# A change to a kernel

A Trainium2 kernel in raw Bass. Each change is traced through the code before it is run; then its result is given, and at the end why.

## The inputs

From the reference program:

~~~python
D_MODEL = 1024
BATCH = 1
SEQ = 512
DEPTH = 2
N_MIXERS = 2
N_RET = (DEPTH + 1) // 2
N_S5 = DEPTH // 2
RET_HEADS = 4
RET_DK = D_MODEL // RET_HEADS
RET_DV = 2 * RET_DK
RET_QK = RET_HEADS * RET_DK
RET_V = RET_HEADS * RET_DV
RET_PROJ = 2 * RET_QK + 2 * RET_V
RET_CHUNK = 128
ROPE_BASE = 10000.0
S5_GROUP = 16
S5_GROUPS = D_MODEL // S5_GROUP
S5_STATE = 64
DT_MIN = 1e-3
DT_MAX = 1e-1
D_FF = 2816
CONV_W = 3
EPS = 1e-6
GRID_W = 64
CTX_LEN = 256
N_FOURIER_GROUPS = 4
FOURIER_GROUP_DIM = D_MODEL // 8
FOURIER_WIDTH = N_FOURIER_GROUPS * FOURIER_GROUP_DIM
N_SGU_HEADS = 4
SGU_HEAD_DIM = D_MODEL // 8
SGU_WIDTH = N_SGU_HEADS * SGU_HEAD_DIM
CHUNK = 128
EVEN_IN_WIDTH = FOURIER_WIDTH + 2 * SGU_WIDTH
EVEN_OUT_WIDTH = FOURIER_WIDTH + SGU_WIDTH
NA_HEADS = 16
NA_HEAD_DIM = D_MODEL // NA_HEADS
WIN_H = 8
WIN_W = 16
N_MOD = 6
NEG_INF = -1e30
N_EVEN = (DEPTH + 1) // 2
N_ODD = DEPTH // 2
_drawn_inputs = setup_inputs
def setup_inputs(seed=0):
    out = dict(first_inputs(seed))
    for name, value in second_inputs(seed + 1).items():
        if name != "x":
            out[name + "_2"] = value
    return out
def setup_inputs(seed=0):
    import zlib
    import numpy as np
    out = dict(_drawn_inputs(seed))
    spreads = {}
    factors = {'s5_lam_re': 8.0,
     's5_c_im': 2.816,
     'ffn_conv_b': 5.138,
     'even_b_s_2': 3.402,
     'odd_q_g_2': 8.0,
     'odd_k_g_2': 8.0,
     'odd_rpb_2': 8.0,
     'ffn_conv_b_2': 8.0}
    for name, (base, spread) in spreads.items():
        noise = np.random.default_rng([zlib.crc32(name.encode()), seed]).standard_normal(out[name].shape)
        drawn = base * np.exp(spread * noise) if base else spread * noise
        out[name] = __import__('jax').numpy.asarray(drawn.astype(out[name].dtype))
    for name, factor in factors.items():
        out[name] = (out[name] * factor).astype(out[name].dtype)
    return out
~~~

## The kernel

This version passes the check below. Parts that the changes do not touch are left out, as marked.

~~~python
import math
from contextlib import ExitStack
import numpy as np
import concourse.bass as bass
from concourse import mybir
F = mybir.dt.float32
R = mybir.dt.float32r
B16 = mybir.dt.bfloat16
I32 = mybir.dt.int32
ALU = mybir.AluOpType
ACT = mybir.ActivationFunctionType
AX = mybir.AxisListType.X
P = 128
L = 512
# ... lines 15 to 41 left out
def ada_when(a):
    if a < 48:
        return 1 + (a - 16) * 3 // 2
    if a < 96:
# ... lines 46 to 52 stand in the diff
    SEQ.append(_a)
    WHEN.append(ada_when(_a))
    for _st, _at in (("ffn0", 44), ("s5", 84), ("ffn1", 106), ("evx", 130), ("ffn3", 191)):
        if _a == _at:
            SEQ += [(_st, _n) for _n in range(3)]
            WHEN += [WHEN[-1] + 3] * 3
ADA_AT = {}
# ... lines 60 to 66 stand in the diff
        return a // 48, i % 2, i // 2
    if i < 24:
        return a // 48, 2, i - 16
# ... lines 70 to 72 left out
class Signal:
# ... lines 74 to 77 left out
    def up(self, *names, by=1):
        self.n += by
        for name in names:
            self.at[name] = self.n
        return by
class Nothing:
    def then_inc(self, handle, by):
        return self
# ... lines 86 to 96 left out
    def wait_ge(self, signal, name):
        if self.e is not None:
            self.wait_own(signal, signal.at[name])
    def wait_own(self, signal, value):
        if self.e is not None and value > self.met.get(signal, 0):
            self.met[signal] = value
            self.e.wait_ge(signal.h, value)
# ... lines 104 to 107 left out
    def activation(self, out, in_, func, **k):
        return Nothing() if self.e is None else self.e.activation(out, in_, func, **k)
# ... lines 110 to 129 left out
    def dma_start(self, out, in_):
        return Nothing() if self.e is None else self.e.dma_start(out, in_)
# ... lines 132 to 143 left out
def build(nc, d):
    top = ExitStack()
    with top:
        n_tensors = [0]
        def sb(stack, name, shape, dt=F):
            n_tensors[0] += 1
            return stack.enter_context(nc.sbuf_tensor(f"{name}_{n_tensors[0]}", shape, dt))
        signals = []
        def sig(name):
            signals.append(Signal(top.enter_context(nc.semaphore(name))))
            return signals[-1]
        bk = [top.enter_context(nc.psum_tensor(f"bk{i}", [P, 512], F)) for i in range(8)]
        X = sb(top, "X", [P, 8, L])
# ... lines 157 to 160 left out
        HH = sb(top, "HH", [P, 8, L], R)
        with ExitStack() as sc:
            Yf = sb(sc, "Yf", [P, 8, L])
        HL = sb(top, "HL", [P, 8, L], R)
# ... lines 165 to 170 left out
        rest = sb(top, "rest", [P, 2, 1024], B16)
# ... lines 172 to 182 left out
        re, tb, f0, s5, f1, ev, ec, f2, c2, od, f3 = (Mem() for _ in range(11))
# ... lines 184 to 197 left out
        with ExitStack() as sc:
# ... lines 199 to 201 left out
            tb.ET, tb.CA = sb(sc, "ET", [P, 2, 4, 8, 16]), sb(sc, "CA", [P, 2, 4, 9, 16])
            tb.tp = sb(sc, "tp", [P, 4, 9, 16])
            tb.dd = sb(sc, "dd", [16, 2, 8, 16])
# ... lines 205 to 217 stand in the diff
        with ExitStack() as sc:
            CX = sb(sc, "CX", [P, 8, LC])
            with ExitStack() as s2:
# ... lines 221 to 236 left out
            with ExitStack() as s2:
# ... lines 238 to 243 left out
                od.BM = [rest[:, :, :].rearrange("p a b -> p (a b)").bitcast(F)[:, 0:896], cs[:, 2, 0:896]]
# ... lines 245 to 251 left out
        s5.tab += [t.rearrange("p (n a) l -> p n (a l)", n=2) for t in (HH[:, 4:8, :].bitcast(F), Yf[:, 4:8, :])]
# ... lines 253 to 259 left out
        E_d = nc.dram_tensor("E_d", (8, P, 1024), F, kind="Internal").ap()
        S_d = nc.dram_tensor("S_d", (len(LEADS), 1024), F, kind="Internal").ap()
        F_d = nc.dram_tensor("F_d", (P, 8, 1024), F, kind="Internal").ap()
        K_d = nc.dram_tensor("K_d", (16, 64, 240), F, kind="Internal").ap()
        M_d = nc.dram_tensor("M_d", (P, 64, 128), F, kind="Internal").ap()
        T_d = nc.dram_tensor("T_d", (P, 4, 1024), F, kind="Internal").ap()
        U_d = nc.dram_tensor("U_d", (1024, 8, 64), F, kind="Internal").ap()
        Y_d = nc.dram_tensor("Y_d", (1024, 8, 64), F, kind="Internal").ap()
        LEAD = {st: ((f1.gh, f1.gl) if st == "ffn1" else (f3.gh, f3.gl) if st == "ffn3" else (HH, HL)) + LEADS[st] for st in LEADS}
        def ret_halves(h):
            return (HH[:, 4:8, :], HL[:, 4:8, :]) if h == 3 else (re.oh, re.ol)
# ... lines 271 to 273 left out
        def lead_shift(st, m):
            n = 2 * list(LEADS).index(st) + m
# ... lines 276 to 282 left out
        def head_pair(who, m):
            if who == "q":
                return bk[[7, 5][m] if m < 2 else 6][:, :], od.Q[:, m % 2, :], wk[3 if m == 1 else 1][:, :], bk[7 if m == 0 else 6][:, 0:8], od.rq[:, m % 2, 0:8], od.Q[:, m % 2, :]
            if who == "k":
                return bk[7][:, :], wk[2][:, :], wk[3][:, :], bk[7][:, 0:8], od.rq[:, m % 2, 8:16], od.K[:, m % 2, :]
# ... lines 288 to 296 stand in the diff
        dve_wl, dve_evac, dve_half, dve_step = sig("dve_wl"), sig("dve_evac"), sig("dve_half"), sig("dve_step")
        dve_x, dve_mod = sig("dve_x"), sig("dve_mod")
        pool_step = sig("pool_step")
        in_raw = [sig(f"in_raw{i}") for i in range(NR)]
        in_ada, in_first, in_cond = [sig(f"in_ada{i}") for i in range(NA)], [sig(f"in_first{i}") for i in range(14)], [sig(f"in_cond{i}") for i in range(3)]
        in_pv, in_cst, in_x = sig("in_pv"), sig("in_cst"), [sig(f"in_x{i}") for i in range(2)]
        in_pos, in_bc, in_ctx = sig("in_pos"), sig("in_bc"), sig("in_ctx")
        in_decay = [sig(f"in_decay{i}") for i in range(2)]
        in_even, in_mask = [sig("in_evenx"), sig("in_evenc")], sig("in_mask")
# ... lines 306 to 314 stand in the diff
        def wait_mod(e, layer, part):
            e.wait_ge(dve_mod, (layer, part, 7))
        def ada_place(a):
# ... lines 318 to 320 left out
        def columns(o, i):
            return o.rearrange("p (b r c) -> p b r c", b=4, c=16), i.rearrange("p (r b c) -> p b r c", b=4, c=16)
        def pe_claim(e, b, freed):
            if b in e.bank:
                e.wait_ge(*e.bank[b])
            e.bank[b] = freed
# ... lines 327 to 335 left out
        def pe_gemm(e, name, n_out, nk, xh, xl, ready, t, banks, freed, fresh=False, first=0):
            m0 = first
            if fresh:
                m0 = first + 2
                u = e.unit + 1
                for m in range(2):
                    pe_claim(e, banks[first + m], freed(first + m))
# ... lines 343 to 357 left out
            for m in range(m0, n_out):
                b = banks[m % len(banks)]
                pe_claim(e, b, freed(m))
# ... lines 361 to 375 left out
        def pe_gemm_tok(e, name, n_tt, xh, xl, ready, banks, freed):
# ... lines 377 to 515 left out
        def pe_tables(e):
            for _ in range(15):
                yield True
            for bt in range(8):
                q0 = 4 * bt
                yield True
                for ri in range(2):
                    pe_claim(e, 5, (act_step, ("E", bt, ri)))
# ... lines 524 to 526 left out
                    i.then_inc(pe_side.h, pe_side.up(("E", bt, ri)))
                    yield True
                for hf in range(2):
                    b, rows = 5 - hf, slice(64 * hf, 64 * hf + 64)
                    pe_claim(e, b, (act_step, ("K", bt, hf)))
# ... lines 532 to 538 left out
        def pe_s5(e):
            def project(u):
                pe_gemm(e, ("u", u), 2, 8, lambda k: HH[:, k, :], lambda k: HL[:, k, :], pe_halves("s5"), L, [2 * (u % 2), 2 * (u % 2) + 1],
                        lambda m: (act_evac, ("u", 2 * u + m)), fresh=(u == 1))
            def states(qr):
                e.wait_ge(in_U[qr], "Ux")
                at, E = table("E", qr)
                for n in range(2):
                    e.wait_ge(in_tab[at + n], ("E", qr))
                for ri in range(2):
                    pe_claim(e, 4 + ri, (dve_evac, ("v", qr)))
                    for n in range(2):
                        for q in range(4):
                            for hf in range(2):
                                c0, c1 = ri * 512 + q * 128 + 64 * hf, 256 * n + 64 * q
                                i = e.matmul(bk[4 + ri][64 * hf:64 * hf + 64, c1:c1 + 64], E[:, n, c0:c0 + 64],
                                             s5.Ux[:, 16 * qr + 8 * n + 2 * q + hf, :], True, True)
                i.then_inc(pe_side.h, pe_side.up(("S", qr)))
            def past(qr):
                at, M = table("M", qr)
                for hf in range(2):
                    pe_claim(e, Y_BANK[qr] + hf, (act_evac, ("y", qr, hf)))
                for n in range(2):
                    e.wait_ge(in_tab[at + n], ("M", qr))
                    for gg in range(8):
                        c1 = 256 * n + 64 * (gg // 2)
                        i = e.matmul(bk[Y_BANK[qr] + gg % 2][:, c1:c1 + 64], M[:, n, gg * 128:gg * 128 + 128], s5.Ux[:, 16 * qr + 8 * n + gg, :], n == 0 and gg < 2, False)
                i.then_inc(pe_side.h, pe_side.up(("M", qr)))
            def out(qr):
                at, Ft = table("F", qr)
                e.wait_ge(dve_step, ("z", qr))
                for n in range(2):
                    e.wait_ge(in_tab[at + n], ("F", qr))
                    for q in range(4):
                        for ri in range(2):
                            for hf in range(2):
                                c0, c1, rows = (4 * ri + q) * 128, 256 * n + 64 * q, slice(64 * hf, 64 * hf + 64)
                                i = e.matmul(bk[Y_BANK[qr] + hf][:, c1:c1 + 64], Ft[rows, n, c0:c0 + 128], s5.z[rows, qr % 2, ri, 4 * n + q, :], False, n + ri == 2 and q == 3)
                                if n + ri == 2 and q == 3:
                                    i.then_inc(pe_side.h, pe_side.up(("F", qr, hf)))
            pe_lead(e, "s5", [("u", 0, m) for m in range(2)], lambda m: (act_evac, ("u", m)))
            project(1)
            project(2)
            project(3)
# ... lines 583 to 605 stand in the diff
                        ready(e, k)
                        c = slice(k * 128, k * 128 + 128)
                        e.matmul(bk[n][:, :], wh[(u + n) % NH][:, c], HH[:, k, :], k == 0, False)
                        e.matmul(bk[n][:, :], wh[(u + n) % NH][:, c], HL[:, k, :], False, False)
                        i = e.matmul(bk[n][:, :], wl[(u + n) % NH][:, c], HH[:, k, :], False, k == 7)
# ... lines 611 to 615 left out
            for m in range(1, 8):
                pe_gemm(e, ("glu", m), 2, 8, lambda k: HH[:, k, :], lambda k: HL[:, k, :], pe_halves("glu"), L,
                        [2 * (m % 2), 2 * (m % 2) + 1], freed(m), first=(m == 1))
        def pe_even(e, st, v, hh, hl, t):
# ... lines 620 to 629 left out
            def over_c(g):
                e.wait_ge(act_evac, (st, "fu", g))
                for tt in range(nt):
                    pe_claim(e, 4 + tt % 2, (act_evac, (st, "Ac", g, tt)))
                    e.matmul(bk[4 + tt % 2][:, 0:256], v.fT[:, g, tt * 128:tt * 128 + 128], v.dc[:, :], True, True
                             ).then_inc(pe_side.h, pe_side.up((st, "Ac", g, tt)))
            def over_l(g):
                pe_claim(e, g, (dve_evac, (st, "ob", g)))
# ... lines 638 to 647 left out
            for g in range(4):
                b = 4 + g % 2
                pe_claim(e, b, (dve_evac, (st, "ob", 4 + g)))
# ... lines 651 to 656 left out
        def pe_odd(e):
            xh, xl = lambda k: HH[:, k, :], lambda k: HL[:, k, :]
            x_ready, c_ready = pe_halves("odd"), pe_halves("odc")
# ... lines 660 to 776 left out
            def output(m, k):
# ... lines 778 to 787 left out
                if k == 7:
                    i.then_inc(pe_main.h, pe_main.up(("odd", "out", m), ("unit", u_out + m)))
# ... lines 790 to 882 left out
        def act_split(e):
# ... lines 884 to 888 left out
            e.activation(wh[u % NH][:, :], raw[u % NR][:, :], ACT.Copy).then_inc(act_wh.h, act_wh.up(u))
# ... lines 890 to 910 left out
        def act_ada_load(e, p):
            if p < len(SEQ):
                e.wait_ge(dve_mod, ("unit", p - NA))
# ... lines 914 to 922 left out
                e.dma_start(to, src).then_inc(s.h, s.up(p, by=16))
# ... lines 924 to 929 left out
        def act_square(e, st, src, j, t, after, direct=False):
# ... lines 931 to 938 left out
        def act_square_two(e, m):
            e.wait_ge(dve_x, ("ffn1", 1, m))
            for st, s, ring, gain in (("fin", ssq, wk[0:2], 1.0), ("evx", wk[4], wk[2:4], vec("fng", m))):
                if m >= 3:
                    e.wait_ge(pool_step, ("sq", st, m - 2))
                e.activation((ring[m % 2] if m else s)[:, :], X[:, m, :], ACT.Square, scale=gain).then_inc(act_step.h, act_step.up(("sq", st, m)))
        def act_lead(e, st, j):
# ... lines 946 to 951 left out
            e.activation(xh[:, j, :], X[:, j, :], ACT.Identity, scale=lead_scale(st, j)).then_inc(act_half.h, act_half.up(("l", st, j)))
        def act_first(e, st, names, evac):
# ... lines 954 to 963 left out
            for j in range(8):
# ... lines 965 to 967 left out
                e.activation(HH[:, j, :], wk[j % 4][:, :], ACT.Identity, bias=mod(ms, shift, j), scale=1.0).then_inc(act_half.h, act_half.up(("h", st, j)))
                if j in (3, 4):
                    m = j - 3
                    e.wait_ge(dve_step, ("fix", st, m))
                    e.wait_ge(dve_mod, ("lead", st, m))
# ... lines 973 to 986 left out
        def act_norm(e, st, t, ms, parts, dh, pace=1):
            for _ in range(pace - 1):
                yield True
            act_root(e, st, t)
            if st != "ret":
                wait_mod(e, LAYER_OF[ms], parts[0])
            yield True
            for j in range(8):
                e.wait_ge(dve_step, ("sc", st, j))
                e.activation(dh[:, j, :t], norm_ring(st, t)[j % 4], ACT.Identity, bias=mod(ms, parts[0], j), scale=1.0).then_inc(act_half.h, act_half.up(("h", st, j)))
                if j % 2:
                    for _ in range(pace):
                        yield True
        def act_halve(e, name, dst, src, after):
            for w in after:
                e.wait_ge(*w)
            e.activation(dst, src, ACT.Copy).then_inc(act_half.h, act_half.up(name))
        def act_ret(e):
            st = {}
            ra, rb, sqt, rstd = wk[0], wk[1], wk[2:4], wk[4]
            def project(h):
# ... lines 1008 to 1011 left out
                for tt in range(4):
# ... lines 1013 to 1015 left out
                    e.activation(re.vv[:, tt, :], bk[tt][:, :], ACT.Copy).then_inc(act_evac.h, act_evac.up(("v", h, tt)))
# ... lines 1017 to 1022 left out
            def attend(h):
                for j in range(4):
# ... lines 1025 to 1027 left out
                    e.activation(re.O[:, j, :], bk[j][:, :], ACT.Copy).then_inc(act_evac.h, act_evac.up(("o", h, j)))
# ... lines 1029 to 1085 left out
        def act_end(e, st, m, done):
            act_square(e, st, X, m, L, [(dve_x, done)])
            act_lead(e, st, m)
        def act_ffn(e, st, f, li, t, causal, nxt):
            for half in range(2):
                for jj in range(HALF):
# ... lines 1092 to 1111 left out
                    act_gemm(e, 2, 8, evac, fresh=(j == (st in LEAD)), soon=(st in ("ffn1", "ffn3")))
# ... lines 1113 to 1124 left out
        def act_tables(e):
# ... lines 1126 to 1134 left out
            for bt in range(8):
                yield True
                for ri in range(2):
                    e.wait_ge(pe_side, ("E", bt, ri))
                    if bt:
                        e.wait_ge(to_K[ri], bt - 1)
                    e.activation(tb.stg[:, ri, :], bk[5][:, :], ACT.Copy).then_inc(act_step.h, act_step.up(("E", bt, ri)))
                    yield True
                for hf in range(2):
                    e.wait_ge(pe_side, ("K", bt, hf))
                    e.wait_ge(to_E[hf], bt)
                    e.activation(tb.KT[hf], bk[5 - hf][0:16, :], ACT.Copy).then_inc(act_step.h, act_step.up(("K", bt, hf)))
                    yield True
# ... lines 1148 to 1159 stand in the diff
                    e.activation(s5.Yx[:, 16 * qr + hf:16 * qr + 16:2, :], bk[Y_BANK[qr] + hf][:, :].rearrange("p (g c) -> p g c", c=64), ACT.Copy
                                 ).then_inc(act_evac.h, act_evac.up(("y", qr, hf)))
            def halve(qr):
                for m in (2 * qr, 2 * qr + 1):
                    e.wait_ge(in_Y[qr], "Yf")
                    e.activation(s5.Yf[:, m, :], s5.Yf[:, m, :], ACT.Gelu_apprx_tanh).then_inc(act_step.h, act_step.up(("gelu", m)))
                    act_halve(e, ("h", "glu", m), HH[:, m, :], s5.Yf[:, m, :], [(act_step, ("gelu", m))])
# ... lines 1167 to 1197 left out
        def act_even(e, st, v, hh, t, nxt, src):
            nt = t // 128
            def evac(m):
                e.wait_ge(pe_main, (st, "fu", m))
                dst, f = (v.fT[:, m, :], ACT.Copy) if m < 4 else (v.U[:, m - 4, :], ACT.Gelu_apprx_tanh)
# ... lines 1203 to 1217 left out
            def over_c(g):
                for tt in range(nt):
# ... lines 1220 to 1224 left out
                    e.activation(v.Ac[:, g % 2, tt, :], bk[4 + tt % 2][:, 0:256], ACT.Copy).then_inc(act_evac.h, act_evac.up((st, "Ac", g, tt)))
# ... lines 1226 to 1234 left out
        def act_odd(e):
            def tile(who, m):
# ... lines 1237 to 1243 left out
                else:
# ... lines 1245 to 1247 left out
                    e.activation(to, bank, ACT.Copy).then_inc(act_step.h, act_step.up((who + "f", m)))
# ... lines 1249 to 1258 left out
            def values_of(hb, between):
# ... lines 1260 to 1262 left out
                for who, n, b0, dst in (("vt", 4, 0, od.Vt), ("vc", 2, 4, od.Vc)):
                    for tt in range(n):
                        e.wait_ge(pe_main, (who, hb, tt))
                        e.activation(dst[:, tt, hb * 512:hb * 512 + 512], bk[b0 + tt][:, :], ACT.Copy).then_inc(act_evac.h, act_evac.up((who, hb, tt)))
# ... lines 1267 to 1284 left out
            def turns(i):
# ... lines 1286 to 1288 left out
                e.activation(od.PT[i % 2][:, 0:512], bk[2 * (i % 2)][:, 0:512], ACT.Copy).then_inc(act_evac.h, act_evac.up(("pt", i)))
# ... lines 1290 to 1326 left out
            for m in range(3):
                enter(1 + m)
                act_end(e, "ffn3", m, ("odd", m))
                e.step()
            act_gemm(e, 8, 8, lambda m: act_end(e, "ffn3", m, ("odd", m)), first=3)
        def act_norm_ctx(e):
# ... lines 1333 to 1340 left out
            yield from act_norm(e, "evc", LC, 4, (0, 1), CH)
        def act_program(e):
# ... lines 1343 to 1346 left out
            for j in range(8):
                act_square(e, "ret", X, j, L, [(in_x[j // 4], "x")], direct=True)
            norm = act_norm(e, "ret", L, 0, (0, 1), HH)
# ... lines 1350 to 1360 left out
            act_ffn(e, "ffn0", f0, 0, L, True, ("s5", X))
            e.drain(tables)
            act_s5(e)
            act_ffn(e, "ffn1", f1, 1, L, True, ("evx", X))
            cn = act_norm_ctx(e)
            e.side.append(cn)
            act_even(e, "evx", ev, HH, L, "fx2", X)
            e.drain(cn)
            xn = act_norm(e, "fx2", L, 2, (3, 4), HH)
            e.side.append(xn)
            act_even(e, "evc", ec, CH, LC, "fc2", CX)
            e.drain(xn)
            cn = act_norm(e, "fc2", LC, 4, (3, 4), CH)
# ... lines 1374 to 1380 stand in the diff
            e.side.append(act_norm(e, "odc", LC, 5, (0, 1), od.CH))
            act_odd(e)
            act_ffn(e, "ffn3", f3, 3, L, False, None)
# ... lines 1384 to 1393 left out
        def dve_split(e):
# ... lines 1395 to 1397 left out
            e.tensor_tensor(wl[u % NH][:, :], raw[u % NR][:, :], wh[u % NH][:, :].bitcast(F), ALU.subtract).then_inc(dve_wl.h, dve_wl.up(u))
# ... lines 1399 to 1417 left out
        def dve_bias(e):
            for layer in range(4):
                for part in (1, 4):
                    b = vec(f"adab{layer}", 8 * part, 8)
                    if layer < 2:
                        e.tensor_scalar(b, b, 1.0, None, ALU.add).then_inc(dve_mod.h, dve_mod.up("bias"))
                    else:
                        gain = vec(("n1g" if part == 1 else "n2g") + str(layer - 2), 0, 8)
                        e.scalar_tensor_tensor(b, b, 1.0, gain, ALU.add, ALU.mult).then_inc(dve_mod.h, dve_mod.up("bias"))
        def dve_ada_unit(e, p):
# ... lines 1428 to 1434 left out
            e.wait_ge(dve_mod, "bias")
            for ms, ci in SETS[layer]:
                e.wait_ge(act_step, ("cond", ci))
                if dve_mod.n >= dve_mod.at.get("bias", 0) + 2:
                    e.wait_own(dve_mod, dve_mod.n - 1)
                gain = vec(("n1g" if part == 1 else "n2g") + str(layer - 2), j) if layer >= 2 and part in (1, 4) else 1.0
                e.tensor_tensor_reduce(rest[:, dve_mod.n % 2, :], r, cs[:, ci, :], gain, vec(f"adab{layer}", 8 * part + j),
                                       ALU.mult, ALU.add, mod(ms, part, j)).then_inc(dve_mod.h, dve_mod.up(("unit", p), (layer, part, j)))
        def dve_lead_unit(e, p, st, n):
# ... lines 1444 to 1449 left out
            e.wait_own(dve_mod, dve_mod.n - 1)
            e.tensor_tensor_reduce(rest[:, dve_mod.n % 2, :], r, row, 1.0, 0.0, ALU.mult, ALU.add, lead_shift(st, n - 1)
                                   ).then_inc(dve_mod.h, dve_mod.up(("unit", p), ("unit", p - n), ("lead", st, n - 1)))
# ... lines 1453 to 1468 left out
        def dve_first(e, st, names, evac):
            _, _, ms, (shift, _) = LEAD[st]
            def scaled(j):
                e.wait_ge(dve_step, ("rs", st))
                e.scalar_tensor_tensor(wk[j % 4][:, :], X[:, j, :], lead_scale(st, j), wk[4][:, :], ALU.mult, ALU.mult).then_inc(dve_step.h, dve_step.up(("sc", st, j)))
# ... lines 1474 to 1501 left out
        def dve_final(e):
# ... lines 1503 to 1507 left out
            for j in range(8):
                if j % 3 == 0:
                    yield True
                e.scalar_tensor_tensor(X[:, j, :], X[:, j, :], vec("fng", j), wk[3][:, :], ALU.mult, ALU.mult).then_inc(dve_x.h, dve_x.up(("fin", j)))
        def dve_norm(e, st, src, t, ms, parts, dh, dl, view=None, pace=1):
            for _ in range(pace - 1):
                yield True
            ring = norm_ring(st, t)
            def scaled(j):
                e.wait_ge(dve_step, ("rs", st))
                o, x, r = ring[j % 4], src[:, j, :t], wk[4][:, :t]
                if st == "ret":
                    e.wait_ge(dve_mod, (0, 1, j))
                if view is not None:
                    (ov, xv), (_, rv) = view(o, x), view(o, r)
                    e.tensor_tensor(ov, xv, rv, ALU.mult).then_inc(dve_step.h, dve_step.up())
                    e.wait_own(dve_step, dve_step.n)
                    e.tensor_scalar(o, o, mod(ms, parts[1], j), None, ALU.mult).then_inc(dve_step.h, dve_step.up(("sc", st, j)))
                    return
                e.scalar_tensor_tensor(o, x, mod(ms, parts[1], j), r, ALU.mult, ALU.mult).then_inc(dve_step.h, dve_step.up(("sc", st, j)))
            if st != "ret":
                wait_mod(e, LAYER_OF[ms], parts[1])
                wait_mod(e, LAYER_OF[ms], parts[0])
            dve_rs(e, st, t)
            scaled(0)
            if st == "ret":
                dve_split(e)
                dve_split(e)
            yield True
            for j in range(8):
                if j < 7:
                    if st == "ret" and j >= 2:
                        dve_ada_unit(e, 2 * j + 2)
                        dve_ada_unit(e, 2 * j + 3)
                    scaled(j + 1)
                if st == "ret" and j == 6:
                    dve_split(e)
                e.wait_ge(act_half, ("h", st, j))
                e.scalar_tensor_tensor(dl[:, j, :t], ring[j % 4], mod(ms, parts[0], j), dh[:, j, :t].bitcast(F), ALU.add, ALU.subtract
                                       ).then_inc(dve_half.h, dve_half.up(("h", st, j)))
                if j % 2:
                    for _ in range(pace):
                        yield True
        def dve_low(e, name, dl, src, dh):
            e.wait_ge(act_half, name)
            e.tensor_tensor(dl, src, dh.bitcast(F), ALU.subtract).then_inc(dve_half.h, dve_half.up(name))
        def dve_add(e, name, src, X_, m, t, b, ms, part, before=None):
# ... lines 1555 to 1580 left out
        def dve_ret(e):
# ... lines 1582 to 1588 left out
                        def up(i):
                            return dve_step.h, dve_step.up(("rot", h, w, i))
# ... lines 1591 to 1616 left out
            def tail(h):
# ... lines 1618 to 1636 left out
                def low(j):
                    oh, ol = ret_halves(h)
                    if h:
                        e.wait_ge(pe_main, ("ret", h - 1, 7) if h < 3 else ("g", 3, 3))
                    dve_low(e, ("o", h, j), ol[:, j, :], re.O[:, j, :], oh[:, j, :])
# ... lines 1642 to 1694 left out
                        e.tensor_tensor(pr, tm, ps[:, :t], ALU.mult).then_inc(dve_evac.h, dve_evac.up((st, "up", j, 1)))
# ... lines 1696 to 1711 left out
        def dve_tables(e):
            z = lambda i: tb.sp[:, i, :]
            lr, li = vec("lre", 0, 32), vec("lim", 0, 32)
            def up(*names):
                return dve_step.h, dve_step.up(*names)
# ... lines 1717 to 1804 left out
            for to, by in ((tb.lo, None), (tb.hi, tb.lo)):
                if by is not None:
                    own()
                    turn(by, 7, A8[:, 1, :], A8[:, 2, :], A8[:, 1, :], A8[:, 2, :])
# ... lines 1809 to 1815 left out
        def dve_s5(e):
            def states(qr):
                co, si = (s5.T[:, qr % 2, n, :, :] for n in range(2))
                w = [t[:, :].rearrange("p (q c) -> p q c", c=64) for t in wk[0:4]]
                vr, vi = (bk[4 + ri][:, :].rearrange("p (q c) -> p q c", c=64) for ri in range(2))
                def up(*names):
# ... lines 1822 to 1827 stand in the diff
                e.tensor_tensor(w[2], vi, co, ALU.mult).then_inc(*up())
                e.tensor_tensor(w[3], vr, si, ALU.mult).then_inc(dve_evac.h, dve_evac.up(("v", qr)))
                e.wait_ge(dve_step, ("p", qr, 0))
                e.tensor_tensor(s5.v[:, 0, :, :], w[0], w[1], ALU.add).then_inc(*up(("r", qr)))
                e.wait_ge(dve_evac, ("v", qr))
                e.tensor_tensor(s5.v[:, 1, :, :], w[2], w[3], ALU.subtract).then_inc(*up(("i", qr)))
                e.wait_ge(pool_step, ("rho", qr))
                for ri in range(2):
                    e.wait_ge(dve_step, ("ri"[ri], qr))
                    row = s5.v[:, ri, :, :].rearrange("p q c -> p (q c)")
                    e.tensor_tensor_scan(row, s5.rho[:, qr % 2, :, :].rearrange("p q c -> p (q c)"), row, 0.0, ALU.mult, ALU.add).then_inc(*up(("scan", qr, ri)))
                sr, si_, c, s_ = s5.v[:, 0, :, 0:63], s5.v[:, 1, :, 0:63], co[:, :, 0:63], si[:, :, 0:63]
                x = [t[:, :, 0:63] for t in w]
                e.wait_ge(dve_step, ("scan", qr, 0))
                e.tensor_tensor(x[0], sr, c, ALU.mult).then_inc(*up())
                e.tensor_tensor(x[3], sr, s_, ALU.mult).then_inc(*up())
                e.wait_ge(dve_step, ("scan", qr, 1))
                e.tensor_tensor(x[1], si_, s_, ALU.mult).then_inc(*up(("p", qr, 1)))
                e.tensor_tensor(x[2], si_, c, ALU.mult).then_inc(*up(("p", qr, 2)))
                if qr >= 2:
                    e.wait_ge(pe_side, ("F", qr - 2, 1))
                e.wait_ge(pool_step, "z0")
                e.wait_ge(dve_step, ("p", qr, 1))
                e.tensor_tensor(s5.z[:, qr % 2, 0, :, 1:64], x[0], x[1], ALU.subtract).then_inc(*up())
                e.wait_ge(dve_step, ("p", qr, 2))
                e.tensor_tensor(s5.z[:, qr % 2, 1, :, 1:64], x[2], x[3], ALU.add).then_inc(*up(("z", qr)))
            def low(qr):
                for m in (2 * qr, 2 * qr + 1):
                    dve_low(e, ("h", "glu", m), HL[:, m, :], s5.Yf[:, m, :], HH[:, m, :])
            dve_first(e, "s5", [("u", 0, m) for m in range(2)], lambda m: None)
            for u in range(1, 4):
# ... lines 1859 to 1869 stand in the diff
                    s = wk[2 + m % 2]
                    e.wait_ge(pe_main, ("glu", m, 1))
                    e.wait_ge(act_evac, ("glu", m))
# ... lines 1873 to 1876 left out
                    xs = X[:, m, :].rearrange("p (c s) -> p s c", s=8)
                    e.tensor_tensor(xs, xs, s[:, :].rearrange("p (s c) -> p s c", s=8), ALU.add).then_inc(dve_x.h, dve_x.up(("s5", m)))
# ... lines 1879 to 1920 left out
        def dve_odd(e):
# ... lines 1922 to 1979 left out
            def low(m):
                dve_low(e, ("h", "ot", m), HL[:, m, :], od.OT[m][:, :], HH[:, m, :])
# ... lines 1982 to 1992 left out
            for p in range(32):
# ... lines 1994 to 2008 left out
                if p in (26, 27):
                    for j in range(3):
                        low(3 * (p - 26) + j)
                if p == 30:
                    low(6)
# ... lines 2014 to 2025 left out
            low(7)
            def add(m):
                dve_add(e, ("odd", m), ("odd", "out", m), X, m, L, OUT_BANK[m], 3, 2)
                dve_end(e, "ffn3", m, 8)
# ... lines 2030 to 2035 left out
        def dve_norm_ctx(e):
            for _ in range(8):
                yield True
            yield from dve_norm(e, "evc", CX, LC, 4, (0, 1), CH, CL)
        def dve_program(e):
# ... lines 2041 to 2051 left out
            e.drain(dve_norm(e, "ret", X, L, 0, (0, 1), HH, HL))
# ... lines 2053 to 2055 left out
            dve_ffn(e, "ffn0", f0, 0, 0, X, L, True, "s5")
            e.drain(tables)
            dve_s5(e)
            dve_ffn(e, "ffn1", f1, 1, 1, X, L, True, "evx")
            cn = dve_norm_ctx(e)
            e.side.append(cn)
            dve_even(e, "evx", ev, HH, HL, X, L, 2)
            e.drain(cn)
            xn = dve_norm(e, "fx2", X, L, 2, (3, 4), HH, HL)
            e.side.append(xn)
            dve_even(e, "evc", ec, CH, CL, CX, LC, 4)
            e.drain(xn)
            cn = dve_norm(e, "fc2", CX, LC, 4, (3, 4), CH, CL)
# ... lines 2069 to 2075 stand in the diff
            e.side.append(dve_norm(e, "odc", CX, LC, 5, (0, 1), od.CH, od.CL))
            dve_odd(e)
            dve_ffn(e, "ffn3", f3, 3, 3, X, L, False)
        def pool_square(e, st, t):
# ... lines 2080 to 2086 left out
        def pool_shift(e, st):
            ms, (part, _) = LEADS[st]
            wait_mod(e, LAYER_OF[ms], part)
            e.dma_start(S_d[list(LEADS).index(st)].rearrange("(p j) -> p j", j=8), mods[:, ms, 8 * part:8 * part + 8]).then_inc(to_S.h, to_S.up(st, by=16))
        def pool_cond(e, k):
            e.dma_start(cs[:, k, :], d["cond"][k].partition_broadcast(P)).then_inc(in_cond[k].h, in_cond[k].up("cond", by=16))
        def pool_decay(e, h):
            e.dma_start(re.D[:, h % 2, :], d["decay"][:, h, :]).then_inc(in_decay[h % 2].h, in_decay[h % 2].up(h, by=16))
        def pool_ret(e):
            for h in range(4):
                if h == 2:
                    pool_shift(e, "ffn0")
# ... lines 2099 to 2101 left out
                for j in range(1, 4):
# ... lines 2103 to 2105 left out
                    elif h:
# ... lines 2107 to 2114 left out
        def pool_tables(e):
            def up(*names):
                return pool_step.h, pool_step.up(*names)
# ... lines 2118 to 2120 left out
            e.dma_start(tb.bc[:, :, :, :], d["s5bc"]).then_inc(in_bc.h, in_bc.up("bc", by=16))
# ... lines 2122 to 2124 left out
            for bt in range(8):
                e.dma_start(K_d[:, 8 * bt:8 * bt + 8, 0:112], zero.rearrange("p (g n) -> p g n", n=112)).then_inc(to_zero.h, to_zero.up("zero", by=16))
# ... lines 2127 to 2158 left out
            def first_powers(bt):
                if bt:
                    e.wait_ge(pe_side, ("E", bt - 1, 1))
                powers(tb.ET, 8, slice(7, None, -1), br, bi, 4 * bt, False, ("ET", bt))
            first_powers(0)
            for bt in range(8):
                if bt >= 2:
                    own()
                e.dma_start(tb.dd[:, bt % 2, :, :], d["ddiag"][:, 8 * bt:8 * bt + 8, :]).then_inc(in_dd[bt % 2].h, in_dd[bt % 2].up(bt, by=16))
# ... lines 2168 to 2172 left out
                e.dma_start(F_d[:, bt, :].rearrange("p (a n) -> p a n", n=128), tb.CA[:, :, :, 1:9, :].rearrange("p r q k i -> p (r q) (k i)")
                            ).then_inc(to_F.h, to_F.up(bt, by=16))
                for ri in range(2):
                    e.wait_ge(act_step, ("E", bt, ri))
                    e.dma_start(E_d[bt, :, ri * 512:ri * 512 + 512], tb.stg[:, ri, :]).then_inc(to_E[ri].h, to_E[ri].up(bt, by=16))
# ... lines 2178 to 2185 left out
                for hf in range(2):
# ... lines 2187 to 2190 left out
                    e.dma_start(K_d[:, 8 * bt + hf:8 * bt + 8:2, 112:240], K).then_inc(to_K[hf].h, to_K[hf].up(bt, by=16))
            pool_shift(e, "ffn1")
            e.wait_ge(to_K[0], 7)
            e.wait_ge(to_K[1], 7)
            for s in range(8):
                e.dma_start(M_d[16 * s:16 * s + 16, :, :], K_d[:, :, 112 - 16 * s:240 - 16 * s]).then_inc(to_M.h, to_M.up("M", by=16))
            thi, tlo = (tb.bc[:, 2 + n, :, :].rearrange("p (a b) i -> p a (b i)", a=2).rearrange("p a (q k) -> p a q k", k=8) for n in range(2))
            e.wait_ge(pool_step, "moved")
            for qr in range(4):
# ... lines 2200 to 2206 left out
                elif qr == 0:
                    e.wait_ge(pe_side, ("E", 7, 1))
# ... lines 2209 to 2222 left out
                e.dma_start(T_d[:, qr, :], T[:, 0:1024]).then_inc(to_T[qr % 2].h, to_T[qr % 2].up(qr, by=16))
                for j in ((1,), (2,), (3, 4), (5, 6))[qr]:
                    pool_square_tile(e, "s5", ssq, norm_ring("s5", L), j, L)
            for n in range(2):
# ... lines 2227 to 2233 stand in the diff
            def load_turn(qr):
                s = in_T[qr % 2]
                e.dma_start(s5.T[:, qr % 2, :, :, :].rearrange("p a q c -> p (a q c)"), T_d[:, qr, :]).then_inc(s.h, s.up(("T", qr), by=16))
                e.wait_own(pool_step, pool_step.n)
# ... lines 2238 to 2244 stand in the diff
            e.wait_ge(dve_x, ("ffn0", 1, 7))
            e.wait_ge(to_F, 7)
            e.wait_ge(to_E[0], 7)
# ... lines 2248 to 2257 left out
            store_y(e, 0, 0)
            e.wait_ge(dve_step, ("z", 1))
            load_turn(3)
            for qr in range(1, 4):
                store_y(e, qr, 0)
        def pool_even_tables(e, v, t, s):
            e.dma_start(v.dl[:, :, :, :], d[f"dft{t}"]).then_inc(s.h, s.up(by=16))
            if v is ev:
                e.dma_start(v.wsT, d["wsT"]).then_inc(s.h, s.up(by=16))
                e.dma_start(v.bsr, d["bs"]).then_inc(s.h, s.up(by=16))
            e.dma_start(v.dc[:, :], d["dftc"]).then_inc(s.h, s.up("tables", by=16))
        def pool_odd(e):
# ... lines 2270 to 2275 left out
            def fetch(h):
                e.dma_start(od.Bh[h % 2], d["rpb"][:, h, :]).then_inc(in_bias[h % 2].h, in_bias[h % 2].up(h, by=16))
# ... lines 2278 to 2288 left out
            e.dma_start(od.MK, d["mask"]).then_inc(in_mask.h, in_mask.up("mask", by=16))
# ... lines 2290 to 2300 left out
        def pool_program(e):
            e.dma_start(re.posi[:, :], d["pos"].partition_broadcast(P)).then_inc(in_pos.h, in_pos.up("pos", by=16))
# ... lines 2303 to 2313 left out
            pool_shift(e, "evx")
# ... lines 2315 to 2318 left out
            e.dma_start(CX[:, :, :], d["ctx"]).then_inc(in_ctx.h, in_ctx.up("ctx", by=16))
            pool_even_tables(e, ev, L, in_even[0])
            pool_square(e, "evc", LC)
            pool_square(e, "fx2", L)
# ... lines 2323 to 2330 stand in the diff
        def sync_ada(e, a):
            to, s = ada_place(a)
            e.dma_start(to, d["ada"][a]).then_inc(s.h, s.up(a, by=16))
        def sync_weights(e, u):
            if u >= NR:
                e.wait_ge(act_wh, u - NR)
                e.wait_ge(dve_wl, u - NR)
            e.dma_start(raw[u % NR][:, :], d["wts"][PLAN[u]]).then_inc(in_raw[u % NR].h, in_raw[u % NR].up(u, by=16))
        def sync_x(e, n):
# ... lines 2340 to 2355 stand in the diff
            at, _ = table(kind, qr)
            for n in range(2):
                bt = 2 * qr + n
# ... lines 2359 to 2388 stand in the diff
            e.dma_start(pv[:, :], d["pv"]).then_inc(in_pv.h, in_pv.up("pv", by=16))
            e.dma_start(cst[:, :], d["cst"]).then_inc(in_cst.h, in_cst.up("cst", by=16))
            for n in range(2):
                sync_x(e, n)
            for a in range(17):
                sync_ada(e, a)
                if a in (3, 5, 9, 12):
                    sync_weights(e, (3, 5, 9, 12).index(a))
# ... lines 2397 to 2401 left out
            for m in range(8):
                e.wait_ge(dve_x, ("ffn3", 1, m))
                e.dma_start(d["out"][:, m, :], X[:, m, :]).then_inc(out_sem.h, out_sem.up("out", by=16))
# ... lines 2405 to 2566 left out
~~~

## The check

Each version is built for the chip and then run in the instruction-level simulator with its race detector on. The run must end, and the outputs must be finite and agree with the reference within bounds. A version can fail by a data race, a semaphore race, a deadlock, NaN or inf, wrong values, a read of memory that it has not written, or a refusal by the build. The simulator fills memory that was never written with NaN and refuses most reads of bytes that still belong to an earlier tile.

## Change 1, to the kernel above

~~~diff
--- before.py
+++ after.py
@@ -46,7 +46,7 @@
         return 49 + (a - 48) * 3 // 2 if a < 53 else 62 + (a - 53) * 13 // 9
     if a < 144:
         return 122 + (a - 96) * 15 // 8
-    return 214 + (a - 144) * 3
+    return 214 + (a - 144) * 7 // 3
 LEADS = {"ffn0": (0, (3, 4)), "s5": (1, (0, 1)), "ffn1": (1, (3, 4)), "evx": (2, (0, 1)), "ffn3": (3, (3, 4))}
 SEQ, WHEN = [], []
 for _a in range(192):
@@ -60,7 +60,8 @@
 for _p in range(16, len(SEQ)):
     WHEN[_p] = max(WHEN[_p], WHEN[_p - 1], WHEN[_p - NA] + 2)
     ADA_AT.setdefault(WHEN[_p], []).append(_p)
-TABLES = [("E", 0), ("M", 0), ("E", 1), ("F", 0), ("M", 1), ("E", 2), ("F", 1), ("M", 2), ("E", 3), ("F", 2), ("M", 3), ("F", 3)]
+TABLES = [("E", 0), ("M", 0), ("E", 1), ("M", 1), ("F", 0), ("E", 2), ("M", 2), ("F", 1), ("E", 3), ("M", 3), ("F", 2), ("F", 3)]
+TABLE_AT = [0, 1, 2, 3, 4, 5, 0, 1, 2, 3, 4, 0]
 def ada_part(a):
     i = a % 48
     if i < 16:
@@ -205,13 +206,13 @@
             tb.stg = sb(sc, "stg", [P, 2, 512])
             f0.gh, f0.gl = sb(sc, "gh", [P, HALF, L], R), sb(sc, "gl", [P, HALF, L], R)
         with ExitStack() as sc:
-            s5.uS = sb(sc, "uS", [P, 4, 8, 64])
+            s5.uS = sb(sc, "uS", [P, 2, 8, 64])
             s5.Ux = sb(sc, "Ux", [P, 64, 64])
             s5.Yx, s5.Yf = s5.Ux, Yf
-            s5.tab = [sb(sc, "tab", [P, 2, 1024]) for _ in range(3)]
+            s5.tab = [sb(sc, "tab", [P, 2, 1024]) for _ in range(4)]
             s5.T = sb(sc, "T", [P, 2, 2, 8, 64])
             s5.rho = sb(sc, "rho", [P, 2, 8, 64])
-            s5.v = sb(sc, "v", [P, 2, 8, 64])
+            s5.v = rest[:, :, :].rearrange("p a b -> p (a b)").bitcast(F).rearrange("p (a q c) -> p a q c", a=2, q=8)
             s5.z = sb(sc, "z", [P, 2, 2, 8, 64])
         with ExitStack() as sc:
             f1.gh, f1.gl = sb(sc, "gh", [P, HALF, L], R), sb(sc, "gl", [P, HALF, L], R)
@@ -288,9 +289,9 @@
             b = bk[5 if m else 6]
             return b[:, 0:LC], wk[4][:, 0:LC], wk[4][:, LC:L], b[:, 0:4], od.rq[:, m % 2, 16:20], od.Kc[:, m % 2, :]
         def table(kind, qr):
-            i = TABLES.index((kind, qr)) % 5
+            i = TABLE_AT[TABLES.index((kind, qr))]
             return 2 * i, s5.tab[i]
-        Y_BANK = [6, 2, 6, 4]
+        Y_BANK = [6, 2, 6, 2]
         OUT_BANK = [7, 6, 5, 3, 0, 1, 2, 3]
         pe_main, pe_norm, pe_side = sig("pe_main"), sig("pe_norm"), sig("pe_side")
         act_wh, act_evac, act_half, act_step = sig("act_wh"), sig("act_evac"), sig("act_half"), sig("act_step")
@@ -306,9 +307,9 @@
         in_bias = [sig(f"in_bias{i}") for i in range(2)]
         to_E, to_F, to_K, to_M = [sig(f"to_E{i}") for i in range(2)], sig("to_F"), [sig(f"to_K{i}") for i in range(2)], sig("to_M")
         to_zero = sig("to_zero")
-        in_tab, in_T = [sig(f"in_tab{i}") for i in range(10)], [sig(f"in_T{i}") for i in range(2)]
+        in_tab, in_T = [sig(f"in_tab{i}") for i in range(12)], [sig(f"in_T{i}") for i in range(2)]
         to_T, in_dd = [sig(f"to_T{i}") for i in range(2)], [sig(f"in_dd{i}") for i in range(2)]
-        to_U, in_U = [sig(f"to_U{i}") for i in range(4)], [sig(f"in_U{i}") for i in range(4)]
+        to_U, in_U = [sig(f"to_U{i}") for i in range(8)], [sig(f"in_U{i}") for i in range(4)]
         to_Y, in_Y = [[sig(f"to_Y{i}{w}") for i in range(4)] for w in "ab"], [sig(f"in_Y{i}") for i in range(4)]
         to_S = sig("to_S")
         out_sem = sig("out_sem")
@@ -583,23 +584,22 @@
             states(0)
             past(0)
             states(1)
+            past(1)
             out(0)
-            past(1)
             states(2)
+            past(2)
             out(1)
-            past(2)
             states(3)
+            past(3)
             out(2)
-            past(3)
             out(3)
             def freed(m):
                 return lambda w: (act_evac, ("glu", m)) if w == 0 else (dve_evac, ("glu", m))
             ready, u = pe_halves("glu"), e.unit + 1
-            for n in range(3):
-                pe_claim(e, n, freed(n // 2)(n % 2))
             for k0 in range(0, 8, 2):
                 for n in range(3):
                     if k0 == 0:
+                        pe_claim(e, n, freed(n // 2)(n % 2))
                         e.wait_ge(act_wh, u + n)
                         e.wait_ge(dve_wl, u + n)
                     for k in (k0, k0 + 1):
@@ -1148,12 +1148,12 @@
         def act_s5(e):
             def evac(m):
                 e.wait_ge(pe_main, ("u", m // 2, m % 2))
-                if m >= 4:
-                    e.wait_ge(to_U[m // 2 - 2], "u")
-                e.activation(s5.uS[:, m % 4, :, :].rearrange("p s c -> p c s"), bk[m % 4][:, :].rearrange("p (c s) -> p c s", s=8), ACT.Copy
+                if m >= 2:
+                    e.wait_ge(to_U[m - 2], "u")
+                e.activation(s5.uS[:, m % 2, :, :].rearrange("p s c -> p c s"), bk[m % 4][:, :].rearrange("p (c s) -> p c s", s=8), ACT.Copy
                              ).then_inc(act_evac.h, act_evac.up(("u", m)))
                 e.wait_ge(act_evac, ("u", m))
-                e.dma_start(U_d[128 * m:128 * m + 128, :, :], s5.uS[:, m % 4, :, :]).then_inc(to_U[m // 2].h, to_U[m // 2].up("u", by=16))
+                e.dma_start(U_d[128 * m:128 * m + 128, :, :], s5.uS[:, m % 2, :, :]).then_inc(to_U[m].h, to_U[m].up("u", by=16))
             def result(qr):
                 for hf in range(2):
                     e.wait_ge(pe_side, ("F", qr, hf))
@@ -1374,7 +1374,7 @@
             e.side.append(cn)
             act_ffn(e, "fx2", f2, 2, L, False, ("odd", X))
             e.drain(cn)
-            xn = act_norm(e, "odd", L, 3, (0, 1), HH, 6)
+            xn = act_norm(e, "odd", L, 3, (0, 1), HH, 10)
             e.side.append(xn)
             act_ffn(e, "fc2", c2, 2, LC, False, ("odc", CX))
             e.drain(xn)
@@ -1822,6 +1822,7 @@
                     return dve_step.h, dve_step.up(*names)
                 e.wait_ge(pe_side, ("S", qr))
                 e.wait_ge(in_T[qr % 2], ("T", qr))
+                e.wait_own(dve_mod, dve_mod.n)
                 e.wait_own(dve_step, dve_step.n)
                 e.tensor_tensor(w[0], vr, co, ALU.mult).then_inc(*up())
                 e.tensor_tensor(w[1], vi, si, ALU.mult).then_inc(*up(("p", qr, 0)))
@@ -1859,11 +1860,9 @@
                 dve_gemm(e, 2, 8, lambda m: None, fresh=(u == 1))
             while e.split < e.unit + 4:
                 dve_split(e)
-            for qr in range(3):
+            for qr in range(4):
                 states(qr)
-            low(0)
-            states(3)
-            for qr in range(1, 4):
+            for qr in range(4):
                 low(qr)
             def evac(m, w):
                 if w:
@@ -2069,7 +2068,7 @@
             e.side.append(cn)
             dve_ffn(e, "fx2", f2, 2, 2, X, L, False)
             e.drain(cn)
-            xn = dve_norm(e, "odd", X, L, 3, (0, 1), HH, HL, columns, 6)
+            xn = dve_norm(e, "odd", X, L, 3, (0, 1), HH, HL, columns, 10)
             e.side.append(xn)
             dve_ffn(e, "fc2", c2, 2, 4, CX, LC, False)
             e.drain(xn)
@@ -2227,7 +2226,7 @@
                 e.wait_ge(to_T[n], 2 + n)
         def store_y(e, qr, w):
             e.wait_ge(act_evac, ("y", qr, 1))
-            for s in range(4 * w, 4 * w + 4):
+            for s in range(8) if qr < 3 else range(4 * w, 4 * w + 4):
                 e.dma_start(Y_d[256 * qr:256 * qr + 256, s, :].rearrange("(g i) c -> i g c", i=16),
                             s5.Yx[16 * s:16 * s + 16, 16 * qr:16 * qr + 16, :]).then_inc(to_Y[w][qr].h, to_Y[w][qr].up("y", by=16))
         def pool_s5(e):
@@ -2238,7 +2237,8 @@
                 e.tensor_copy(s5.rho[:, qr % 2, :, 1:64], A8[:, 0, 8 * qr:8 * qr + 8].unsqueeze(2).to_broadcast([P, 8, 63])
                               ).then_inc(pool_step.h, pool_step.up(("rho", qr)))
             def fetch_u(qr):
-                e.wait_ge(to_U[qr], "u")
+                for m in (2 * qr, 2 * qr + 1):
+                    e.wait_ge(to_U[m], "u")
                 for s in range(8):
                     e.dma_start(s5.Ux[16 * s:16 * s + 16, 16 * qr:16 * qr + 16, :],
                                 U_d[256 * qr:256 * qr + 256, s, :].rearrange("(g i) c -> i g c", i=16)).then_inc(in_U[qr].h, in_U[qr].up("Ux", by=16))
@@ -2323,8 +2323,8 @@
             e.wait_ge(pe_main, ("evx", "out", 7))
             pool_even_tables(e, ec, LC, in_even[1])
             pool_square(e, "fc2", LC)
+            pool_shift(e, "ffn3")
             pool_square(e, "odd", L)
-            pool_shift(e, "ffn3")
             pool_square(e, "odc", LC)
             pool_odd(e)
             pool_square(e, "ffn3", L)
@@ -2340,16 +2340,16 @@
             e.dma_start(X[:, 4 * n:4 * n + 4, :], d["x"][:, 4 * n:4 * n + 4, :]).then_inc(in_x[n].h, in_x[n].up("x", by=16))
         def sync_table(e, i):
             kind, qr = TABLES[i]
-            if i < 3:
+            if i < 4:
                 e.wait_ge(dve_x, ("ffn0", 1, 7))
                 for n in range(2):
                     e.wait_ge(to_T[n], 2 + n)
                     e.wait_ge(to_E[n], 7)
                 e.wait_ge(to_F, 7)
-            elif i < 5:
+            elif i < 6:
                 e.wait_ge(pe_main, ("u", 3, 1))
             else:
-                was = TABLES[i - 5]
+                was = [TABLES[n] for n in range(i) if TABLE_AT[n] == TABLE_AT[i]][-1]
                 e.wait_ge(pe_side, (*was, 1) if was[0] == "F" else ("S", was[1]) if was[0] == "E" else was)
             if kind == "M":
                 e.wait_ge(to_M, "M")
@@ -2359,30 +2359,23 @@
                 src = E_d[bt] if kind == "E" else F_d[:, bt, :] if kind == "F" else M_d[:, 8 * bt:8 * bt + 8, :].rearrange("p g n -> p (g n)")
                 e.dma_start(s5.tab[at // 2][:, n, :], src).then_inc(in_tab[at + n].h, in_tab[at + n].up((kind, qr), by=16))
         def sync_fetch_y(e, qr):
-            for w in range(2):
+            for w in range(2 if qr == 3 else 1):
                 e.wait_ge(to_Y[w][qr], "y")
             e.wait_ge(pe_side, ("F", qr, 1))
             e.dma_start(s5.Yf[:, 2 * qr:2 * qr + 2, :], Y_d[256 * qr:256 * qr + 256].rearrange("(m p) s c -> p m (s c)", p=128)
                         ).then_inc(in_Y[qr].h, in_Y[qr].up("Yf", by=16))
         def sync_s5(e, u):
             if u == U_S5 + 3:
-                for i in range(3):
+                for i in range(4):
                     sync_table(e, i)
             if u == U_S5 + 13:
-                for i in (3, 4, 5):
+                for i in (4, 5, 6):
                     sync_table(e, i)
             if u == U_S5 + 14:
-                for i in (6, 7, 8):
+                for i in range(7, 12):
                     sync_table(e, i)
-                store_y(e, 0, 1)
-                for i in (9, 10):
-                    sync_table(e, i)
-                sync_fetch_y(e, 0)
-                sync_table(e, 11)
-                store_y(e, 1, 1)
-                sync_fetch_y(e, 1)
-                store_y(e, 2, 1)
-                sync_fetch_y(e, 2)
+                for qr in range(3):
+                    sync_fetch_y(e, qr)
                 store_y(e, 3, 1)
                 sync_fetch_y(e, 3)
         def sync_program(e):
~~~

### Trace

1. The diff, in order.
 - `ada_when`: layer 3 slope 3 becomes 7/3.
 - `TABLES` is reordered and `TABLE_AT` added.
 - `uS` 4 slots to 2, `s5.tab` 3 tiles to 4, `s5.v` becomes a view of `rest`.
 - `table()` uses `TABLE_AT`; `Y_BANK[3]` goes from 4 to 2.
 - `in_tab` has 12, `to_U` has 8.
 - PE: each `past` precedes the `out` of the previous quarter; the glu claim moves into the loop.
 - ACT: `uS` and `to_U` indices.
 - Pace 10 for the "odd" norm on ACT and DVE.
 - DVE: a wait on `dve_mod`; `low` after all `states`.
 - Pool: `store_y` width, `fetch_u` waits, `pool_shift("ffn3")` earlier.
 - Sync: table guards, fetch order.

2. Space. `uS` falls from 4·8·64·4 = 8192 to 4096 bytes, `s5.v` drops 4096, and a table adds 2·1024·4 = 8192. The net change is 0 bytes. Semaphores grow by 2 + 4 = 6; the Trainium skill gives 256 per core, and the printed lists stay well under that.

3. Table slots. Four tiles plus the two appended views give 0..5: slot 4 is `HH[:, 4:8]`, slot 5 is `Yf[:, 4:8]`. By `TABLE_AT`: E0→0, M0→1, E1→2, M1→3, F0→4, E2→5, M2→0, F1→1, E3→2, M3→3, F2→4, F3→0. Semaphores run from 0 to 11, which fits 12. Are reuses guarded? The "was" expression takes the last earlier index in the slot: i=6 waits S0, i=7 M0, i=8 S1, i=9 M1, i=10 `("F",0,1)`, i=11 M2 (list [0, 6], last 6). Each is the last reader of its slot. M1 (i=3) goes to a fresh tile and takes the `ffn0` waits and `to_M`. Slots 4 and 5 take the `("u", 3, 1)` wait, after the last projection's reads of HH. All hold.

4. The HH and Yf views at the tail. F2 sits in `HH[:, 4:8]`. `halve(2)` writes HH 4 and 5 after `in_Y[2]`, whose DMA is issued after `("F", 2, 1)`, so `out(2)` has read it. `Yf[:, 4:6]` is written by `sync_fetch_y(2)` after F2, and S2 precedes that on PE. Closed.

5. PSUM. Banks: states 4,5; past 6,7 / 2,3 / 6,7 / 2,3. `past(1)` claims 2,3 against the evacuation of `("u", 6)` and `("u", 7)`. `past(2)` claims 6,7 on y0, and `out(0)` is earlier on PE. `past(3)` claims 2,3 on y1, and `out(1)` is earlier. Could an open group lose its bits? The skill says the start flag clears a whole bank; while group 0 is open in 6,7, `past(1)` starts in 2,3 only, so the clear does not reach it. States in 4,5 claim `("v", qr-1)`.

6. The glu claim. Bank 2's previous user is now y(3,0). `pe_claim(e, n, ...)` at `k0 == 0` precedes the first write to bank n. Then `pe_gemm` with `first=1` claims bank 3, waiting y(3,1). Banks 0 and 1 wait on u 4 and 5. Closed.

7. `uS`. m=0 → slot 0, m=1 → slot 1, m=2 waits `to_U[0]`, m=7 waits `to_U[5]`. Each semaphore carries one DMA of 16, and `fetch_u(qr)` waits for both 2qr and 2qr+1. Complete.

8. `s5.v` in `rest`. `rest` holds 2·1024·2 = 4096 bytes, exactly 2·8·64 fp32, and the same bitcast already makes `od.BM`. Its other printed writers are the discarded outputs of the reduces on DVE, each counted on `dve_mod`. `e.wait_own(dve_mod, dve_mod.n)` comes before v's first write. Can a later ada unit overwrite v during its reads? The reads x0, x3, x1, x2 count on `dve_step`, and the wait on `("p", qr, 2)`, the last of them, stands before the z write. All reads are over before any later unit. Consecutive states are separated by `wait_own(dve_step, dve_step.n)`.

9. Cycles in the S5 tail. Sync reaches `fetch_y(0)` only after i=11, which waits M2. `past(2)` needs y0 and M2's table, not a halving. ACT's calling order is left out; even `result(0), halve(0), result(1)` lets M2 occur, because y1 is needed only by `past(3)`, after M2. DVE's `states(3)` needs T3, loaded by Pool after `store_y(0, 0)` and `("z", 1)`; both precede it. `low(0)` after `states(3)` starves nobody, as only glu reads it.

10. Y stores. For qr<3, Pool issues s=0..7 onto `to_Y[0][qr]`, reaching 128, and "y" names the last value; the fetch waits `w=0` only. For qr=3 the halves stay split and both are waited. All 8 rows are stored.

11. The ada schedule. Part 3 of layer 3 ends at about a=182: 214+88 = 302, against 328; a=191 is at 323 and its leads at about 326. Counting 64, 66, 24, 66, 20, 20, 66 units puts fx2 at about 260..326. Would `pool_shift("ffn3")`, now ahead of `pool_square("odd")`, stall what DVE needs before unit 302? The odd squares begin with fx2's last outputs, about 315, so the shift's condition is met first. Keeping the old order would have put the squares ahead of the earlier leads; the move fits. Parts 0 and 1 end near 249, before the "odd" norm. The detail of `act_ada_load` is left out.

12. Pace 10. Both generators take 9+1+4·10 = 50 yields, the same on ACT and DVE, so their handshakes stay aligned. About 66 units of fc2 contain them, ahead of the last outputs; both are drained afterwards. The step points are left out.

13. Weighing. The riskiest new access is v in `rest`, closed by the `dve_mod` wait and by `("p", qr, 2)`. The remaining doubt is the unseen step order around the ffn3 leads and the fc2 norm. No fault was found; a pass is expected.

Verdict before the run: it passes the check (chance of passing: 81 in 100).

### Result

The version passed the check. It also gave the right result on a Trainium2 chip.

## Why change 1 passed

A near version deadlocked:

~~~text
DeadlockException: Deadlock detected!
simulate(): machine quiescent with 6 timeline(s) still parked — deadlock:
  Core 0: ACT waits for PL, PL waits for ACT.
  Core 0: ACT is stuck at I-9396 (DMACopy, kernel.py:132): to_S (Sem201) is 64 and must be >= 80. PL I-11465 (DMACopy, kernel.py:132) would add 16, but comes 6 instructions after I-11456, where PL is stuck.
  Core 0: PL is stuck at I-11456 (EventSemaphore, just before kernel.py:112): act_step (Sem106) is 168 and must be >= 169. ACT I-9402 (Activation, kernel.py:110) would add 1, but comes 4 instructions after I-9396, where ACT is stuck; 160 more instructions would add to it.
[cut]
~~~

From that version to this one:

~~~diff
--- before.py
+++ after.py
@@ -2324,6 +2324,6 @@
             pool_even_tables(e, ec, LC, in_even[1])
             pool_square(e, "fc2", LC)
+            pool_shift(e, "ffn3")
             pool_square(e, "odd", L)
-            pool_shift(e, "ffn3")
             pool_square(e, "odc", LC)
             pool_odd(e)
~~~

The tightest place is the order of `pool_shift(e, "ffn3")` and `pool_square(e, "odd", L)` on Pool. The new slope `(a - 144) * 7 // 3` moves the last layer-3 unit, a = 191, from 355 to 323, so the ffn3 lead entries of `WHEN` fall at about 326 instead of 358, and their loads on ACT come earlier too; the lines that place the loads are left out.

Each shift adds 16 to `to_S`, and "ffn3" is the fifth key of `LEADS`. In the near version `to_S` stood at 64 and ACT's DMACopy I-9396 needed 80. Pool's I-11465, which would add the 16, came after I-11456, where Pool waited for `act_step` 169. ACT would supply that by I-9402, behind its own stuck DMA. The message names no tags; likely I-9396 is an ffn3 lead load and I-11456 a wait in the odd squares.

With the shift first, Pool waits only for `wait_mod(e, LAYER_OF[ms], part)`, on DVE units that `SEQ` puts before the leads, and issues the fifth increment without waiting for an odd square.

The kernel before the change had the squares first too; its later leads, 32 counts on, are likely what protected it. The rule, that in-order queues must not each hold the increment the other awaits, comes from the message and the code.

The trace in hindsight. The forecast was right. Step 11 decided it: it saw that "the old order would have put the squares ahead of the earlier leads", which is the near version's cycle.

One statement is false. Step 9 says "y1 is needed only by `past(3)`"; `store_y(e, 1, 0)` on Pool also waits for `("y", 1, 1)`. No cycle follows.

Step 11's unit counts, its a = 182 and the "about 315", and step 12's 66 units, rest on left-out lines, as does the ACT order in step 9. The pass settles the doubt about the step order around the ffn3 leads and the fc2 norm in the simulator; the chip gave the right result in its own run.

To carry over. When a change makes loads on one queue come earlier, check that the queue which produces their data issues it before any wait on work that stands behind those loads.
